# A change to a kernel

A Trainium2 kernel in raw Bass for eight cores. Each change is traced through the code before it is run; then its result is given, and at the end why.

## The inputs

From the reference program:

~~~python
D_MODEL = 1024
BATCH = 8
SEQ = 4096
DEPTH = 1
CHUNK = 64
Q_BLOCK = 128
LRU_WIDTH = 512
LRU_BLOCKS = 8
LRU_BLOCK_DIM = LRU_WIDTH // LRU_BLOCKS
CONV_WIDTH = 4
LRU_C = 8.0
MLA_HEADS = 8
QK_NOPE_DIM = 64
QK_ROPE_DIM = 32
V_HEAD_DIM = 64
Q_LORA_RANK = 384
KV_LORA_RANK = 256
ROPE_THETA = 10000.0
MLA_WIDTH = MLA_HEADS * V_HEAD_DIM
D_MIX = LRU_WIDTH + MLA_WIDTH
IN_COLS = 2 * LRU_WIDTH + Q_LORA_RANK + KV_LORA_RANK + QK_ROPE_DIM
D_FF = 2816
EPS = 1e-6
def setup_inputs(seed: int = 0) -> dict:
    key = jax.random.key(seed)
    ks = iter(jax.random.split(key, 40))
    f32 = jnp.float32
    def nrm(shape, fan_in):
        return jax.random.normal(next(ks), shape, f32) * (fan_in ** -0.5)
    def gain(shape):
        return 1.0 + 0.01 * jax.random.normal(next(ks), shape, f32)
    def bias(shape):
        return 0.01 * jax.random.normal(next(ks), shape, f32)
    L = DEPTH
    x = jax.random.normal(next(ks), (BATCH, SEQ, D_MODEL), f32)
    offset = jax.random.randint(next(ks), (BATCH, 1), 0, 65536, dtype=jnp.int32)
    positions = (offset + jnp.arange(SEQ, dtype=jnp.int32)[None, :]).astype(jnp.int32)
    a0 = jax.random.uniform(next(ks), (L, LRU_WIDTH), f32, 0.9, 0.999)
    sa = a0 ** (1.0 / LRU_C)
    lru_lambda = jnp.log(sa) - jnp.log1p(-sa)
    return {
        "x": x,
        "positions": positions,
        "g_ffn1_pre": gain((L, D_MODEL)),
        "g_ffn1_post": gain((L, D_MODEL)),
        "w_ffn1_gate": nrm((L, D_MODEL, D_FF), D_MODEL),
        "w_ffn1_up": nrm((L, D_MODEL, D_FF), D_MODEL),
        "w_ffn1_down": nrm((L, D_FF, D_MODEL), D_FF),
        "g_mix_pre": gain((L, D_MODEL)),
        "g_mix_post": gain((L, D_MODEL)),
        "w_in": nrm((L, D_MODEL, IN_COLS), D_MODEL),
        "conv_w": nrm((L, CONV_WIDTH, LRU_WIDTH), CONV_WIDTH),
        "conv_b": bias((L, LRU_WIDTH)),
        "w_lru_a": nrm((L, LRU_BLOCKS, LRU_BLOCK_DIM, LRU_BLOCK_DIM), LRU_BLOCK_DIM),
        "b_lru_a": bias((L, LRU_WIDTH)),
        "w_lru_x": nrm((L, LRU_BLOCKS, LRU_BLOCK_DIM, LRU_BLOCK_DIM), LRU_BLOCK_DIM),
        "b_lru_x": bias((L, LRU_WIDTH)),
        "lru_lambda": lru_lambda,
        "q_a_norm": gain((L, Q_LORA_RANK)),
        "w_q_b": nrm((L, Q_LORA_RANK, MLA_HEADS * (QK_NOPE_DIM + QK_ROPE_DIM)), Q_LORA_RANK),
        "kv_a_norm": gain((L, KV_LORA_RANK)),
        "w_kv_b": nrm((L, KV_LORA_RANK, MLA_HEADS * (QK_NOPE_DIM + V_HEAD_DIM)), KV_LORA_RANK),
        "w_out": nrm((L, D_MIX, D_MODEL), D_MIX),
        "g_ffn2_pre": gain((L, D_MODEL)),
        "g_ffn2_post": gain((L, D_MODEL)),
        "w_ffn2_gate": nrm((L, D_MODEL, D_FF), D_MODEL),
        "w_ffn2_up": nrm((L, D_MODEL, D_FF), D_MODEL),
        "w_ffn2_down": nrm((L, D_FF, D_MODEL), D_FF),
    }
~~~

## The kernel

This version passes the check below. Parts that the changes do not touch are left out, as marked.

~~~python
import math
from contextlib import ExitStack
import numpy as np
import concourse.bass as bass
import concourse.mybir as mybir
from concourse.bass_utils import run_bass_kernel_spmd
F32 = mybir.dt.float32
BF16 = mybir.dt.bfloat16
I32 = mybir.dt.int32
AF = mybir.ActivationFunctionType
ALU = mybir.AluOpType
D = 1024
S = 4096
T = 512
NT = S // T
# ... lines 16 to 30 left out
PI_CL = float(np.float32(3.1415925))
NF = 2 * NT
# ... lines 33 to 39 stand in the diff
    out = [(("pre", 0), 8)]
    for n in range(NT):
        if n > 0:
            out.append((("prem", n - 1), 8))
        if n < NT - 1:
            out.append((("pre", n + 1), 8))
# ... lines 46 to 48 left out
    out += [(("prem", NT - 1), 8), (("postm", 0), 8), (("q", NT - 1), 3), (("kv", NT - 1), 2), (("pre", NT), 8)]
    for n in range(NT, NF):
        if n < NF - 1:
            out += [(("postm", n - 7), 8), (("pre", n + 1), 8)]
# ... lines 53 to 62 left out
def norm_before(m):
    small = m[0] in ("q", "kv")
    same = [x for x in NORM if (x[0] == m[0] if small else x[0] not in ("q", "kv"))]
# ... lines 66 to 74 stand in the diff
    if kind == "postm":
        return NT + i if i < 2 else 7 + 2 * i
    return 2 * i - 6 if i < NF - 1 else 23
def attention_steps():
    out = {}
    for a in range(1, NT):
# ... lines 81 to 83 left out
        total = 32 * (a + 1) + LAG
        done = 0
        for k, slot in enumerate(slots):
            upto = total * sum(weight[:k + 1]) // sum(weight)
            out[slot] = (a, done, upto)
# ... lines 89 to 94 stand in the diff
    if v == 9:
        return range(32, 32 + LAG)
    return range(0)
def pre_units(i, v):
# ... lines 99 to 105 stand in the diff
    if v == 23:
        out.append(("ss", "q", i))
# ... lines 108 to 126 left out
def active(n, s):
    out = []
    if 0 <= n - 2 < NT and SLOTS + s < TAIL:
        out.append((n - 2, SLOTS + s))
    if 0 <= n - 1 < NT and s < TAIL:
        out.append((n - 1, s))
    return out
def unit_order():
    out = [(("ss", "pre", 0), (3, 4, 5, 6))]
    def put(banks, *keys):
        out.extend((key, banks) for key in keys)
    def put_attention(banks, a, t):
        nkc = 4 * (a + 1)
        if t < 8 * nkc:
            put(banks, ("s", a, t))
        if t >= LAG and (t - LAG) % nkc == 0:
            h = (t - LAG) // nkc
            put((2, 7) if a == 0 else (6 + h % 2,), ("pv", a, h))
    for n in range(NT):
        for s in range(SLOTS):
            put((0, 1, 2), *([("g", n, s), ("u", n, s)] if s < 22 else [("d", n, s - 22)]))
            for i, v in active(n, s):
                put((3, 4, 5, 6, 7), *pre_units(i, v))
            if s == 20 and n < NT - 1:
                put((3, 4, 5, 6, 7), ("ss", "pre", n + 1))
# ... lines 152 to 169 stand in the diff
            if n == NT:
                put(banks, *lru_units(NT - 1, s))
            if s == 2 and n > NT:
                put(banks, ("ss", "post", n - 1))
            if n < NF - 1:
                if 8 <= s < 12:
                    put(banks, ("w", n - 7, 2 * (s - 8)), ("w", n - 7, 2 * (s - 8) + 1))
                if s == 13:
                    put(banks, ("ss", "postm", n - 7))
                if s == 22:
                    put(banks, ("ss", "pre", n + 1))
# ... lines 181 to 210 left out
def build():
# ... lines 212 to 229 left out
    outT = nc.dram_tensor("outT", [D, S], F32, kind="ExternalOutput").ap()
# ... lines 231 to 243 left out
    x3, h13, h23, out3 = [t.rearrange("(c p) t -> p c t", p=128) for t in (xT, h1, h2, outT)]
    with ExitStack() as es:
# ... lines 246 to 249 left out
        def sems(name, n):
            return [sem("%s%d" % (name, k)) for k in range(n)]
# ... lines 252 to 266 left out
        def f32(o, n):
            return AR[:, o:o + 2 * n].bitcast(F32)
        def chunks16(o, n):
            return [b16(o + k * T, T) for k in range(n)]
        def chunks32(o, n):
            return [f32(o + 2 * k * T, T) for k in range(n)]
        HID = chunks16(0, 22)
        XN = chunks16(11264, 8)
        HF = chunks32(15360, 8)
        SG = chunks32(23552, 2)
        SQ = chunks16(25600, 8)
        RS = f32(29696, T)
        XR = [f32(30720, T), f32(101888, T), f32(102912, T)]
        RING = [b16(32256 + 2048 * q, 2048) for q in range(4)]
# ... lines 281 to 286 stand in the diff
        KTS = chunks16(57344, 2)
        KRS = b16(58368, T)
# ... lines 289 to 297 left out
        GL = chunks32(83456, 2)
# ... lines 299 to 315 left out
        ATT0, ATT1 = 0, 93696
        def qt(a):
# ... lines 318 to 325 stand in the diff
            return b16((ATT1 if a else 8192) + T * c, T)
        def values_and_ones(kc, h):
# ... lines 328 to 332 left out
        d_vec, d_bd, d_pw, d_tbl = sem("d_vec"), sem("d_bd"), sem("d_pw"), sem("d_tbl")
        d_w0 = sems("d_wa", 8)
# ... lines 335 to 340 stand in the diff
        d_o = sems("d_o", 8)
        d_pos = sems("d_pos", 2)
        d_tb = sems("d_tb", 2)
        d_qts = sems("d_qts", 4)
        d_kts = sems("d_kts", 2)
        d_krs = sem("d_krs")
        d_vs = sems("d_vs", 2)
        d_yls = sems("d_yls", 2)
        d_yl7 = sems("d_yl7", 2)
        d_kv = sems("d_kv", 2)
        d_q = sems("d_q", 2)
# ... lines 352 to 356 left out
        s_xn = sem("s_xn")
        s_xm = sem("s_xm")
        s_fn = sem("s_fn")
        s_h = sem("s_h")
# ... lines 361 to 378 left out
        s_y = sem("s_y")
# ... lines 380 to 392 left out
        s_rc = sem("s_rc")
# ... lines 394 to 446 left out
        def residual_of(kind, i):
            if kind == "post" and i < NT:
                return x3, h13, i
            if kind == "postm":
                return h13, h23, i
            return h23, out3, i - NT
        with nc.Block() as block:
            @block.sync
# ... lines 455 to 465 stand in the diff
                def load_last_input_again(c):
                    e.wait_ge(s_u, 22 * NT)
                    if c >= 5:
                        e.wait_ge(s_h, 8 * (NT - 1) + c - 4)
                    e.dma_start(out=XR7[c % 5], in_=x3[:, c, (NT - 1) * T:NT * T]).then_inc(d_xr7[c], 16)
                def load_residual(kind, i, c):
# ... lines 472 to 474 left out
                    if k >= 3:
                        e.wait_ge(s_h, 8 * q + c - 2)
                    elif k == 0:
                        e.wait_ge(s_ss, NORM[("kv", NT - 2)] + 1)
                        e.wait_ge(s_h, 8 * NT)
                    if kind == "postm":
                        e.wait_ge(d_o[c], 16 * (finish_no("post", i) + 1))
                    else:
                        e.wait_ge(d_o[c], 16 * (finish_no("postm", i - NT) + 1))
                    e.dma_start(out=XR[k % 3], in_=src[:, c, ti * T:ti * T + T]).then_inc(d_xr[k % 3], 16)
                def store(kind, i, c):
                    _, dst, ti = residual_of(kind, i)
                    e.wait_ge(s_h, 8 * finish_no(kind, i) + c + 1)
                    e.dma_start(out=dst[:, c, ti * T:ti * T + T], in_=HF[c]).then_inc(d_o[c], 16)
                    if kind == "post" and i < NT:
                        if i < NT - 2:
                            load_input(i + 2, c)
                        elif i == NT - 1 and c + 5 < 8:
                            load_last_input_again(c + 5)
                    elif c + 3 < 8:
                        load_residual(kind, i, c + 3)
# ... lines 496 to 526 left out
                def load_pos(b):
                    for k in (0, 1):
                        t0 = (2 * b + k) * T
                        e.dma_start(out=ROPE_X[b % 2][64 * k:64 * k + 64, :].bitcast(I32), in_=pos[0:1, t0:t0 + T].partition_broadcast(64)).then_inc(d_pos[b % 2], 16)
                def store_table(b):
                    e.wait_ge(s_tab, 2 * b + 2)
                    for k in (0, 1):
                        t0 = (2 * b + k) * T
                        e.dma_start(out=ropeT[:, t0:t0 + T], in_=ROPE_X[b % 2][64 * k:64 * k + 64, :]).then_inc(d_tb[b % 2], 16)
                def load_table(i):
                    if i == 0:
                        e.wait_ge(d_tb[0], 64)
                        e.wait_ge(d_tb[1], 64)
                    else:
# ... lines 541 to 548 stand in the diff
                for c in range(8):
                    load_input(0, c)
                load_pos(0)
# ... lines 552 to 558 stand in the diff
                        b = (6, 8, 16, 18).index(k)
                        store_table(b)
# ... lines 561 to 569 stand in the diff
                        for i, v in active(n, s):
                            first_part(i, v)
                        if n < NT - 1 and 23 <= s < 25:
                            for c in range(4 * (s - 23), 4 * (s - 23) + 4):
                                load_input_again(n, c)
                        if n == NT - 1 and s == 23:
# ... lines 576 to 592 stand in the diff
                        load_blocks(BLOCK[slot_block(n, s)] + 3)
                        c, w = divmod(SLOTS * (n - NT) + s - 12, 6)
# ... lines 595 to 597 left out
                        if n > NT:
# ... lines 599 to 602 left out
                            if 5 <= s < 9:
                                store("post", n - 1, 2 * (s - 5))
                                store("post", n - 1, 2 * (s - 5) + 1)
# ... lines 606 to 623 left out
            def _(e):
# ... lines 625 to 634 left out
                def first_part(i, v):
                    if v == 26:
# ... lines 637 to 640 left out
                        e.tensor_tensor(out=KRS[64:96, :], in0=ta[64:96, :], in1=tb[64:96, :], op=ALU.add).then_inc(s_kra, 1)
                        e.wait_ge(s_kra, i + 1)
                        e.dma_start(out=KRd[i, :, :], in_=KRS[64:96, :]).then_inc(d_krs, 16)
                    if 28 <= v < 32:
                        for h in (2 * (v - 28), 2 * (v - 28) + 1):
# ... lines 646 to 649 left out
                            e.tensor_tensor(out=QTS[h % 4][64:96, :], in0=ta[64:96, :], in1=tb[64:96, :], op=ALU.add).then_inc(s_qr, 1)
# ... lines 651 to 699 left out
                for c in range(8):
                    e.wait_ge(d_hi[c], 16)
# ... lines 702 to 712 left out
                for n in range(1, NT):
                    for s in range(SLOTS):
# ... lines 715 to 722 left out
                        if n == NT - 1 and s == 14:
                            e.wait_ge(s_h, 8 * (NT - 1))
# ... lines 725 to 729 left out
                for v in range(TAIL):
                    if v == 0:
                        e.wait_ge(s_dn, 16 * NT)
# ... lines 733 to 739 stand in the diff
                        load_keys(1)
                        load_queries(1, 0)
# ... lines 742 to 753 left out
            def _(e):
# ... lines 755 to 789 left out
                def value(a, t):
                    nkc = 4 * (a + 1)
# ... lines 792 to 796 left out
                    e.matmul(ps[0:96, qlo:T], lhsT=values_and_ones(kc, h), rhs=pt(a, t)[:, qlo:T], start=kc == 0, stop=kc == nkc - 1).then_inc(s_pv, 1)
# ... lines 798 to 802 left out
                def main(n, s):
                    a, t0, t1 = ATT.get((n, s), (0, 0, 0))
                    t = t0
                    if s < 22:
                        Wv = wait_block(("gu", n, s))
                        for half in (0, 1):
                            ps = take(("gu"[half], n, s))
                            for kc in range(8):
                                if s == 0 and half == 0:
                                    e.wait_ge(s_xn, 8 * n + kc + 1)
# ... lines 813 to 878 left out
                def project_out(a, c):
# ... lines 880 to 884 left out
                    for kc in range(8):
                        if c == 0 and kc >= 4:
                            e.wait_ge(s_y, 8 * a + 2 * (kc - 4) + 2)
# ... lines 888 to 892 left out
                sum_up("pre", 0)
                for n in range(NT):
                    for s in range(SLOTS):
# ... lines 896 to 899 left out
                        for i, v in active(n, s):
                            units(i, pre_units(i, v))
                        if s == 20 and n < NT - 1:
                            sum_up("pre", n + 1)
# ... lines 904 to 917 stand in the diff
                        main(n, s)
# ... lines 919 to 922 left out
                        if n < NF - 1:
# ... lines 924 to 926 left out
                            if s == 13:
                                sum_up("postm", n - 7)
# ... lines 929 to 932 left out
            def _(e):
                ac = Chain()
                def square(m, c, src):
                    if c == 0 and m == ("q", NT - 1):
                        e.wait_ge(s_hid, 22 * NT)
                    elif c == 0 and norm_before(m) is not None:
                        e.wait_ge(s_ss, NORM[norm_before(m)] + 1)
                    e.activation(out=squares(m)[c], in_=src, func=AF.Square).then_inc(s_sq, 1)
                def rstd(m, n, dst):
                    k = NORM[m]
                    ps = bank(("ss", m[0], m[1]))
                    e.wait_ge(s_ss, k + 1)
                    e.activation(out=dst, in_=ps, func=AF.Ln, scale=1.0 / n, bias=EPS).then_inc(s_ac, ac.tick())
                    e.wait_ge(s_ac, ac.n)
                    e.activation(out=dst, in_=dst, func=AF.Exp, scale=-0.5).then_inc(s_rs, 1)
# ... lines 948 to 956 left out
                def down_out(n, c):
# ... lines 958 to 962 left out
                    elif n < NF - 1:
                        e.wait_ge(s_xn, 8 * (n + 1) + c + 1)
                        e.wait_ge(d_o[c], 16 * (finish_no("postm", n - 7) + 1))
# ... lines 966 to 968 left out
                def mixer_out(a, c):
# ... lines 970 to 973 left out
                    elif a == 1:
                        e.wait_ge(s_xn, 8 * NT + 8)
                        e.wait_ge(d_o[c], 16 * (finish_no("postm", 0) + 1))
                    else:
                        e.wait_ge(d_o[c], 16 * (finish_no("post", a + 6) + 1))
                    evacuate(("w", a, c), ("postm", a), c)
                def prob(a, t):
# ... lines 981 to 985 left out
                    if G >= 4:
# ... lines 987 to 996 stand in the diff
                def probs(a, t0, t1):
                    nkc = 4 * (a + 1)
# ... lines 999 to 1005 stand in the diff
                    if v == 0:
                        down_out(i, 7)
# ... lines 1008 to 1017 stand in the diff
                        c = v - 19
# ... lines 1019 to 1022 left out
                        square(("q", i), c, bank(("p", i, c)))
# ... lines 1024 to 1091 left out
                for c in range(8):
                    e.wait_ge(d_hi[c], 16)
# ... lines 1094 to 1100 left out
                for n in range(NT):
                    for s in range(SLOTS):
# ... lines 1103 to 1108 left out
                        for i, v in active(n, s):
                            first_part(i, v)
                        if n == 0 and s in (6, 8):
                            sines(s // 2 - 1)
# ... lines 1113 to 1120 stand in the diff
                                else:
                                    e.wait_ge(s_xn, 8)
                                rstd(("pre", n + 1), 1024, RS)
                        if s >= 23:
                            down_out(n, s - 23)
                for v in range(TAIL):
                    if v == 1:
# ... lines 1128 to 1147 stand in the diff
                for n in range(NT, NF):
                    for s in range(SLOTS):
                        a, t0, t1 = ATT.get((n, s), (0, 0, 0))
                        if s < 22:
# ... lines 1152 to 1157 stand in the diff
                            e.wait_ge(s_hid, J - 1)
                            e.activation(out=SG[J % 2], in_=bank(("g", n, s)), func=AF.Tanh, scale=0.5).then_inc(s_si, 1)
                            if n == NT:
# ... lines 1161 to 1169 stand in the diff
                        if n < NF - 1:
                            if 8 <= s < 12:
                                mixer_out(n - 7, 2 * (s - 8))
                                mixer_out(n - 7, 2 * (s - 8) + 1)
                            if s == 15:
                                if n == NT:
                                    e.wait_ge(s_xn, 8 * n + 8)
                                else:
                                    e.wait_ge(s_fn, 8 * finish_no("post", n - 1) + 8)
                                rstd(("postm", n - 7), 1024, RS)
                            if 17 <= s < 21:
                                for c in (2 * (s - 17), 2 * (s - 17) + 1):
                                    e.wait_ge(s_h, 8 * finish_no("postm", n - 7) + c + 1)
                                    square(("pre", n + 1), c, HF[c])
                            if s == 23:
                                e.wait_ge(s_fn, 8 * finish_no("postm", n - 7) + 8)
# ... lines 1186 to 1194 left out
            def _(e):
                vc = Chain()
                def constants():
# ... lines 1198 to 1214 left out
                    e.tensor_scalar(out=Q_, in0=E_, scalar1=2.0, scalar2=None, op0=ALU.add).then_inc(s_vc, vc.tick())
# ... lines 1216 to 1222 left out
                    for kk in (11, 9, 7, 5, 3, 1):
# ... lines 1224 to 1226 left out
                        e.tensor_scalar(out=P_, in0=P_, scalar1=1.0 / kk, scalar2=None, op0=ALU.add).then_inc(s_vc, vc.tick())
# ... lines 1228 to 1231 left out
                    e.scalar_tensor_tensor(out=P_, in0=P_, scalar=2.0, in1=Q_, op0=ALU.mult, op1=ALU.add).then_inc(s_vc, vc.tick())
# ... lines 1233 to 1236 left out
                def add(m, j):
                    A, B = squares(m)[2 * j], squares(m)[2 * j + 1]
# ... lines 1239 to 1245 stand in the diff
                    for c in range(c0, c1):
                        g = (0 if n < NT else 32) + c
                        e.scalar_tensor_tensor(out=XN[c], in0=H[c], scalar=VEC[:, g:g + 1], in1=RS, op0=ALU.mult, op1=ALU.mult).then_inc(s_xn, 1)
                def finish(kind, i, c):
                    q = finish_no(kind, i)
                    g = (8 if kind == "postm" else 0 if i < NT else 16) + c
                    if kind == "post" and i == NT - 1:
                        res, landed, count = XR7[c % 5], d_xr7[c], 1
                    elif kind == "post" and i < NT:
                        res, landed, count = HI[c], d_hi[c], residual_load(i) + 1
                    else:
                        k = 8 * (q - NT) + c
                        res, landed, count = XR[k % 3], d_xr[k % 3], k // 3 + 1
                    if c == 0:
                        e.wait_ge(s_rs, NORM[(kind, i)] + 1)
                    e.scalar_tensor_tensor(out=HF[c], in0=HF[c], scalar=GP[:, g:g + 1], in1=RS, op0=ALU.mult, op1=ALU.mult).then_inc(s_fn, 1)
                    e.wait_ge(s_fn, 8 * q + c + 1)
                    e.wait_ge(landed, 16 * count)
                    e.tensor_tensor(out=HF[c], in0=HF[c], in1=res, op=ALU.add).then_inc(s_h, 1)
                def angles(b):
# ... lines 1266 to 1271 left out
                    e.tensor_scalar(out=K, in0=X, scalar1=1.0 / TWO_PI, scalar2=MAGIC, op0=ALU.mult, op1=ALU.add).then_inc(s_vc, vc.tick())
                    e.wait_ge(s_vc, vc.n)
                    e.tensor_scalar(out=K, in0=K, scalar1=MAGIC, scalar2=None, op0=ALU.subtract).then_inc(s_vc, vc.tick())
                    for c in (C1, C2, C3):
                        e.wait_ge(s_vc, vc.n)
                        e.scalar_tensor_tensor(out=X, in0=K, scalar=-c, in1=X, op0=ALU.mult, op1=ALU.add).then_inc(s_vc, vc.tick())
                    e.wait_ge(s_vc, vc.n)
                    e.tensor_scalar(out=X, in0=X, scalar1=PI_CL, scalar2=-PI_CL, op0=ALU.min, op1=ALU.max).then_inc(s_ang, 1)
                def cosines(b):
# ... lines 1281 to 1284 left out
                    e.tensor_scalar(out=X[0:32, :], in0=K[0:32, :], scalar1=-2.0, scalar2=1.0, op0=ALU.mult, op1=ALU.add)
                    e.tensor_scalar(out=X[64:96, :], in0=K[64:96, :], scalar1=-2.0, scalar2=1.0, op0=ALU.mult, op1=ALU.add).then_inc(s_tab, 1)
                def first_part(i, v):
# ... lines 1288 to 1298 stand in the diff
                        for c in range(8):
                            e.scalar_tensor_tensor(out=XM[c], in0=HF[c], scalar=VEC[:, 16 + c:17 + c], in1=RS, op0=ALU.mult, op1=ALU.mult).then_inc(s_xm, 1)
                    if v == 21:
                        add(("q", i), 0)
                    if v == 24:
                        add(("kv", i), 0)
# ... lines 1305 to 1334 left out
                def lru_step(i, c, k):
# ... lines 1336 to 1339 left out
                    elif k == 2:
                        e.wait_ge(s_xl, q + 1)
                        e.tensor_copy(out=HALO[:, 3 * c:3 * c + 3], in_=XL[b][:, T:T + 3])
                        e.tensor_scalar(out=CV[b], in0=XL[b][:, 0:T], scalar1=VEC[:, 53 + c:54 + c], scalar2=VEC[:, 69 + c:70 + c], op0=ALU.mult, op1=ALU.add).then_inc(s_vc, vc.tick())
# ... lines 1344 to 1350 left out
                    elif k == 7:
                        e.wait_ge(s_th, q + 1)
                        e.tensor_scalar(out=RR[b], in0=RR[b], scalar1=0.5, scalar2=0.5, op0=ALU.mult, op1=ALU.add)
                        e.tensor_scalar(out=II[b], in0=II[b], scalar1=0.5, scalar2=0.5, op0=ALU.mult, op1=ALU.add).then_inc(s_sig, 1)
                    elif k == 9:
                        e.wait_ge(s_ea, q + 1)
                        e.scalar_tensor_tensor(out=RR[b], in0=RR[b], scalar=1.0, in1=AA[b], op0=ALU.add, op1=ALU.mult).then_inc(s_vc, vc.tick())
                        e.wait_ge(s_vc, vc.n)
                        e.tensor_scalar(out=AA[b], in0=RR[b], scalar1=1.0, scalar2=None, op0=ALU.add).then_inc(s_vc, vc.tick())
                        e.wait_ge(s_vc, vc.n)
                        e.scalar_tensor_tensor(out=RR[b], in0=RR[b], scalar=2.0, in1=RR[b], op0=ALU.add, op1=ALU.mult).then_inc(s_em, 1)
                    elif k == 11:
# ... lines 1363 to 1367 left out
                        e.tensor_tensor_scan(out=CV[b], data0=AA[b], data1=II[b], initial=HS[:, c:c + 1], op0=ALU.mult, op1=ALU.add).then_inc(s_vc, vc.tick())
# ... lines 1369 to 1371 left out
                        e.tensor_tensor(out=CVB[b], in0=CV[b], in1=GL[b], op=ALU.mult).then_inc(s_yl, 1)
                def normalise(a, h):
# ... lines 1374 to 1392 stand in the diff
                    e.tensor_tensor(out=Y[o + 32:o + 64, :], in0=ps[num + 32:num + 64, :], in1=R, op=ALU.mult).then_inc(s_y, 1)
                def normalise_steps(a, steps):
                    nkc = 4 * (a + 1)
                    for t in steps:
                        if t >= LAG and (t - LAG) % nkc == nkc - 1:
                            normalise(a, (t - LAG) // nkc)
                e.memset(ONES[:], 1.0).then_inc(s_const, 1)
                for j in range(4):
                    add(("pre", 0), j)
# ... lines 1402 to 1406 left out
                for n in range(NT):
                    for s in range(SLOTS):
# ... lines 1409 to 1417 left out
                        if n == 0:
                            if s in (1, 2, 8, 9):
                                cosines((1, 2, 8, 9).index(s))
                            if s in (4, 6):
                                angles(s // 2)
                        if n < NT - 1:
                            if 16 <= s < 20:
                                add(("pre", n + 1), s - 16)
                            if s == 22:
                                normed(n + 1, 0, 8)
                        if s in (25, 27, 29):
# ... lines 1429 to 1445 stand in the diff
                        if s < 22:
# ... lines 1447 to 1450 left out
                            e.scalar_tensor_tensor(out=SG[J % 2], in0=SG[J % 2], scalar=1.0, in1=bank(("g", n, s)), op0=ALU.add, op1=ALU.mult).then_inc(s_sg, 1)
# ... lines 1452 to 1457 stand in the diff
                        if n > NT:
                            if s == 1:
                                add(("post", n - 1), 3)
                            if 4 <= s < 8:
                                finish("post", n - 1, 2 * (s - 4))
                                finish("post", n - 1, 2 * (s - 4) + 1)
                        if n < NF - 1:
                            if 9 <= s < 13:
                                add(("postm", n - 7), s - 9)
                            if 16 <= s < 20:
                                finish("postm", n - 7, 2 * (s - 16))
                                finish("postm", n - 7, 2 * (s - 16) + 1)
                            if 18 <= s < 22:
                                add(("pre", n + 1), s - 18)
                            if s == 23:
# ... lines 1473 to 1480 stand in the diff
    return nc
def _lhsT_tiles(Wm):
    K, M = Wm.shape
    return Wm.reshape(K // 128, 128, M).transpose(1, 0, 2)
def pack_weights(inp):
    f32 = np.float32
    out = {}
    for f, pre in ((1, "w_ffn1"), (2, "w_ffn2")):
        Wg = np.asarray(inp[pre + "_gate"][0], f32)
        Wu = np.asarray(inp[pre + "_up"][0], f32)
        Wd = np.asarray(inp[pre + "_down"][0], f32)
# ... lines 1492 to 1530 left out
    def put(col, v):
        v = np.asarray(v, f32).reshape(-1, 128)
        vec[:, col:col + v.shape[0]] = v.T
# ... lines 1534 to 1572 left out
~~~

## The check

Each version is built for the chip and then run in the instruction-level simulator with its race detector on. The run must end, and the outputs must be finite and agree with the reference within bounds. A version can fail by a data race, a semaphore race, a deadlock, NaN or inf, wrong values, a read of memory that it has not written, or a refusal by the build. The simulator fills memory that was never written with NaN and refuses most reads of bytes that still belong to an earlier tile.

## Change 1, to the kernel above

~~~diff
--- before.py
+++ after.py
@@ -33,7 +33,6 @@
 SLOTS = 30
 TAIL = 48
 LAG = 3
-ACT_REC = 5
 def pairs_before(a):
     return 16 * a * (a + 1)
 def norm_order():
@@ -66,9 +65,9 @@
     k = same.index(m)
     return same[k - 1] if k > 0 else None
 def input_load(n):
-    return max(0, 2 * n - 1)
+    return max(0, 2 * n - 3)
 def residual_load(i):
-    return 2 * i + 2
+    return 2 * i
 def finish_no(kind, i):
     if kind == "post" and i < NT:
         return i
@@ -89,6 +88,7 @@
             done = upto
     return out
 ATT = attention_steps()
+ACT_HEADS = [(0, 1), (0, 3), (0, 5), (0, 7)] + [(1, h) for h in range(8)]
 def tail_steps(v):
     if 1 <= v < 9:
         return range(4 * (v - 1), 4 * v)
@@ -99,7 +99,7 @@
     out = []
     if v == 2:
         out.append(("ss", "post", i))
-    if v == 14:
+    if v == (14 if i < NT - 1 else 10):
         out.append(("ss", "prem", i))
     if 18 <= v < 24:
         out.append(("p", i, v - 18))
@@ -152,18 +152,19 @@
     for v in range(TAIL):
         for t in tail_steps(v):
             put_attention((0, 1), 0, t)
-        if v in (17, 18):
-            put((0, 1, 2), *(("w", 0, c) for c in range(4 * (v - 17), 4 * (v - 17) + 4)))
-        if v == 22:
+        if v in (13, 14):
+            put((0, 1, 2), *(("w", 0, c) for c in range(4 * (v - 13), 4 * (v - 13) + 4)))
+        if v == 17:
             put((0, 1, 2), ("ss", "postm", 0))
-        if v == 29:
+        if v == 27:
             put((0, 1, 2), ("ss", "pre", NT))
-        for i, w in active(NT, v):
+        for i, w in reversed(active(NT, v)):
             put((3, 4, 5, 6), *pre_units(i, w))
     for n in range(NT, NF):
         for s in range(SLOTS):
             a, t0, t1 = ATT.get((n, s), (0, 0, 0))
-            banks = (0, 1, 2) if t1 > t0 else (0, 1, 2, 3, 4, 5)
+            near = t1 > t0 or (s in (20, 21) and (n, 22) in ATT)
+            banks = (0, 1, 2) if near else (0, 1, 2, 3, 4, 5)
             put(banks, *([("g", n, s), ("u", n, s)] if s < 22 else [("d", n, s - 22)]))
             for t in range(t0, t1):
                 put_attention((3, 4, 5), a, t)
@@ -281,6 +282,7 @@
         XR7 = chunks32(11264, 4) + [XR[0]]
         RING0 = RING + [b16(67072 + 2048 * q, 2048) for q in range(4)]
         HI = chunks32(40448, 8)
+        X1 = chunks32(48640, 8)
         WLAT = b16(48640, 6144)
         QN = chunks16(54784, 3)
         KVN = chunks16(56320, 2)
@@ -318,8 +320,8 @@
             return b16(ATT1 if a else ATT0, 4096).rearrange("p (h t) -> p h t", h=8)
         def pt(a, k):
             return b16((ATT1 if a else ATT0) + 4096 + T * (k % 4), T)
-        def rec(a):
-            return f32((ATT1 if a else ATT0) + 2048, T)[96:128, :]
+        def rec(a, h):
+            return f32((ATT1 if a else ATT0) + 2048 + 1024 * (h % 2), T)[96:128, :]
         def ym(a, c):
             return b16((ATT1 if a else ATT0) + 6144 + T * c, T)
         def yl(a, c):
@@ -335,6 +337,7 @@
         d_wb = sems("d_wb", 8)
         d_w = sems("d_w", 4)
         d_cv = sems("d_cv", 4)
+        d_x1 = sems("d_x1", 8)
         d_hi = sems("d_hi", 8)
         d_xr7 = sems("d_xr7", 8)
         d_xr = sems("d_xr", 3)
@@ -455,11 +458,12 @@
             def _(e):
                 loaded = 0
                 def load_input(n, c):
+                    if n > 1:
+                        e.wait_ge(s_h, 8 * (n - 2) + c + 1)
                     if n == 1:
-                        e.wait_ge(s_xn, c + 1)
-                    elif n > 1:
-                        e.wait_ge(s_h, 8 * (n - 2) + c + 1)
-                    e.dma_start(out=HI[c], in_=x3[:, c, n * T:n * T + T]).then_inc(d_hi[c], 16)
+                        e.dma_start(out=X1[c], in_=x3[:, c, T:2 * T]).then_inc(d_x1[c], 16)
+                    else:
+                        e.dma_start(out=HI[c], in_=x3[:, c, n * T:n * T + T]).then_inc(d_hi[c], 16)
                 def load_input_again(i, c):
                     e.wait_ge(s_xn, 8 * (i + 1) + c + 1)
                     e.dma_start(out=HI[c], in_=x3[:, c, i * T:i * T + T]).then_inc(d_hi[c], 16)
@@ -541,8 +545,11 @@
                         e.wait_ge(s_qm, 8 * i)
                     e.dma_start(out=TBL[64:128, :], in_=ropeT[:, i * T:i * T + T]).then_inc(d_tbl, 16)
                 def first_part(i, v):
-                    if 5 <= v < 13:
+                    if i < NT - 1 and 5 <= v < 13:
                         store("post", i, v - 5)
+                    elif i == NT - 1 and 5 <= v < 9:
+                        store("post", i, 2 * (v - 5))
+                        store("post", i, 2 * (v - 5) + 1)
                     if v == 20:
                         load_table(i)
                 e.dma_start(out=VEC[:], in_=vecs[:, :]).then_inc(d_vec, 16)
@@ -552,7 +559,7 @@
                 load_pos(1)
                 for k in range(38):
                     store_block(k)
-                    if k == 3:
+                    if k == 10:
                         for c in range(8):
                             load_input(1, c)
                     if k in (6, 8, 16, 18):
@@ -561,9 +568,6 @@
                         if b < 2:
                             e.wait_ge(d_tb[b], 32)
                             load_pos(b + 2)
-                    if k == 31:
-                        for c in range(8):
-                            load_input_again(0, c)
                 for n in range(1, NT):
                     for s in range(SLOTS):
                         load_blocks(BLOCK[slot_block(n, s)] + 3)
@@ -576,17 +580,17 @@
                             for c in range(5):
                                 load_last_input_again(c)
                 for v in range(TAIL):
-                    if v in (17, 18):
-                        for q in (2 * (v - 17), 2 * (v - 17) + 1):
+                    if v in (13, 14):
+                        for q in (2 * (v - 13), 2 * (v - 13) + 1):
                             load_blocks(BLOCK[("wo", 0, q)] + 3)
-                    if v == 20:
+                    if v == 15:
                         load_residual("postm", 0, 0)
                         load_residual("postm", 0, 1)
                         load_residual("postm", 0, 2)
-                    if 25 <= v < 29:
-                        store("postm", 0, 2 * (v - 25))
-                        store("postm", 0, 2 * (v - 25) + 1)
-                    for i, w in active(NT, v):
+                    if 20 <= v < 24:
+                        store("postm", 0, 2 * (v - 20))
+                        store("postm", 0, 2 * (v - 20) + 1)
+                    for i, w in reversed(active(NT, v)):
                         first_part(i, w)
                 for n in range(NT, NF):
                     for s in range(SLOTS):
@@ -733,7 +737,7 @@
                         load_queries(0, 0)
                         load_queries(0, 4)
                         load_yl(0)
-                    for i, w in active(NT, v):
+                    for i, w in reversed(active(NT, v)):
                         first_part(i, w)
                     if v == 40:
                         e.wait_ge(s_vo, 4 * NT)
@@ -904,14 +908,14 @@
                 for v in range(TAIL):
                     for t in tail_steps(v):
                         attention(0, t)
-                    if v in (17, 18):
-                        for c in range(4 * (v - 17), 4 * (v - 17) + 4):
+                    if v in (13, 14):
+                        for c in range(4 * (v - 13), 4 * (v - 13) + 4):
                             project_out(0, c)
-                    if v == 22:
+                    if v == 17:
                         sum_up("postm", 0)
-                    if v == 29:
+                    if v == 27:
                         sum_up("pre", NT)
-                    for i, w in active(NT, v):
+                    for i, w in reversed(active(NT, v)):
                         units(i, pre_units(i, w))
                 for n in range(NT, NF):
                     for s in range(SLOTS):
@@ -987,10 +991,10 @@
                         e.wait_ge(s_pv, G - 3)
                     e.activation(out=pt(a, t)[:, qlo:T], in_=ps[:, qlo:T], func=AF.Exp, scale=SCALE).then_inc(s_p, 1)
                 def invert(a, h):
-                    R, den = rec(a), 64 if h % 2 == 0 else 0
+                    R, den = rec(a, h), 64 if h % 2 == 0 else 0
                     e.wait_ge(s_pv, pairs_before(a) + (h + 1) * 4 * (a + 1))
-                    if 8 * a + h > 0:
-                        e.wait_ge(s_y, 8 * a + h)
+                    if 8 * a + h > 1:
+                        e.wait_ge(s_y, 8 * a + h - 1)
                     e.activation(out=R, in_=bank(("pv", a, h))[den:den + 32, :], func=AF.Ln).then_inc(s_ac, ac.tick())
                     e.wait_ge(s_ac, ac.n)
                     e.activation(out=R, in_=R, func=AF.Exp, scale=-1.0).then_inc(s_rc, 1)
@@ -999,7 +1003,7 @@
                     for t in range(t0, t1):
                         if t < 8 * nkc:
                             prob(a, t)
-                        if a < ACT_REC and t >= LAG and (t - LAG) % nkc == nkc - 1:
+                        if t >= LAG and (t - LAG) % nkc == nkc - 1 and (a, (t - LAG) // nkc) in ACT_HEADS:
                             invert(a, (t - LAG) // nkc)
                 def first_part(i, v):
                     n = i + 1
@@ -1008,10 +1012,14 @@
                     if v == 3:
                         e.wait_ge(s_xn, 8 * min(i + 2, NT))
                         rstd(("post", i), 1024, RS)
-                    if 5 <= v < 13:
+                    if i < NT - 1 and 5 <= v < 13:
                         e.wait_ge(s_h, 8 * i + v - 4)
                         square(("prem", i), v - 5, HF[v - 5])
-                    if v == 15:
+                    elif i == NT - 1 and 5 <= v < 9:
+                        for c in (2 * (v - 5), 2 * (v - 5) + 1):
+                            e.wait_ge(s_h, 8 * i + c + 1)
+                            square(("prem", i), c, HF[c])
+                    if v == (15 if i < NT - 1 else 11):
                         e.wait_ge(s_fn, 8 * i + 8)
                         rstd(("prem", i), 1024, RS)
                     if 19 <= v < 22:
@@ -1113,8 +1121,11 @@
                         if n < NT - 1:
                             if 15 <= s < 19:
                                 for c in (2 * (s - 15), 2 * (s - 15) + 1):
-                                    e.wait_ge(d_hi[c], 16 * (input_load(n + 1) + 1))
-                                    square(("pre", n + 1), c, HI[c])
+                                    if n == 0:
+                                        e.wait_ge(d_x1[c], 16)
+                                    else:
+                                        e.wait_ge(d_hi[c], 16 * (input_load(n + 1) + 1))
+                                    square(("pre", n + 1), c, X1[c] if n == 0 else HI[c])
                             if s == 21:
                                 if n > 0:
                                     e.wait_ge(s_xm, 8 * n)
@@ -1128,20 +1139,20 @@
                         e.wait_ge(s_dn, 16 * NT)
                     steps = tail_steps(v)
                     probs(0, steps.start, steps.stop)
-                    if v in (17, 18):
-                        for c in range(4 * (v - 17), 4 * (v - 17) + 4):
+                    if v in (13, 14):
+                        for c in range(4 * (v - 13), 4 * (v - 13) + 4):
                             mixer_out(0, c)
-                    if v == 23:
+                    if v == 18:
                         e.wait_ge(s_xm, 8 * NT)
                         rstd(("postm", 0), 1024, RS)
-                    if 24 <= v < 28:
-                        for c in (2 * (v - 24), 2 * (v - 24) + 1):
+                    if v in (24, 25):
+                        for c in range(4 * (v - 24), 4 * (v - 24) + 4):
                             e.wait_ge(s_h, 8 * finish_no("postm", 0) + c + 1)
                             square(("pre", NT), c, HF[c])
-                    if v == 30:
+                    if v == 28:
                         e.wait_ge(s_fn, 8 * finish_no("postm", 0) + 8)
                         rstd(("pre", NT), 1024, RS)
-                    for i, w in active(NT, v):
+                    for i, w in reversed(active(NT, v)):
                         first_part(i, w)
                 for b in range(4):
                     e.wait_ge(d_qts[b], 16 * 2 * NT)
@@ -1152,6 +1163,9 @@
                             J = 22 * n + s
                             if s == 0 and n > NT:
                                 down_out(n - 1, 7)
+                            if s == 3 and n > NT:
+                                e.wait_ge(s_xn, 8 * n + 8)
+                                rstd(("post", n - 1), 1024, RS)
                             half = t0 + 8 * (t1 - t0) // 16
                             probs(a, t0, half)
                             e.wait_ge(s_g, J + 1)
@@ -1161,9 +1175,6 @@
                                 for c in range(4):
                                     lru_step(NT - 1, c, s - 6 * c)
                             probs(a, half, t1)
-                            if s == 3 and n > NT:
-                                e.wait_ge(s_xn, 8 * n + 8)
-                                rstd(("post", n - 1), 1024, RS)
                         elif n == NT:
                             for c in range(4):
                                 lru_step(NT - 1, c, s - 6 * c)
@@ -1239,7 +1250,7 @@
                     e.wait_ge(s_sq, SQ0[m] + 2 * j + 2)
                     e.tensor_tensor(out=A, in0=A, in1=B, op=ALU.add).then_inc(s_add, 1)
                 def normed(n, c0, c1):
-                    H = HI if n < NT else HF
+                    H = X1 if n == 1 else HI if n < NT else HF
                     e.wait_ge(s_rs, NORM[("pre", n)] + 1)
                     if n > 0:
                         e.wait_ge(s_u, 22 * n)
@@ -1288,11 +1299,16 @@
                     n = i + 1
                     if v == 1:
                         add(("post", i), 3)
-                    if 4 <= v < 12:
+                    if i < NT - 1 and 4 <= v < 12:
                         finish("post", i, v - 4)
-                    if v in (7, 9, 11, 13):
+                    elif i == NT - 1 and 4 <= v < 8:
+                        finish("post", i, 2 * (v - 4))
+                        finish("post", i, 2 * (v - 4) + 1)
+                    if i < NT - 1 and v in (7, 9, 11, 13):
                         add(("prem", i), (v - 7) // 2)
-                    if v == 16:
+                    elif i == NT - 1 and 6 <= v < 10:
+                        add(("prem", i), v - 6)
+                    if v == (16 if i < NT - 1 else 12):
                         e.wait_ge(s_rs, NORM[("prem", i)] + 1)
                         if i > 0:
                             e.wait_ge(s_wg, 4 * i)
@@ -1374,19 +1390,20 @@
                     nkc = 4 * (a + 1)
                     hh = 8 * a + h
                     ps = bank(("pv", a, h))
-                    if a < ACT_REC:
-                        e.wait_ge(s_rc, hh + 1)
+                    if (a, h) in ACT_HEADS:
+                        e.wait_ge(s_rc, ACT_HEADS.index((a, h)) + 1)
                     else:
                         e.wait_ge(s_pv, pairs_before(a) + (h + 1) * nkc)
-                        e.wait_ge(s_y, hh)
+                        if hh > 1:
+                            e.wait_ge(s_y, hh - 1)
                     if h == 0 and a == 1:
                         for b in (0, 1):
                             e.wait_ge(d_vs[b], 16 * 2 * NT)
                     elif h == 0 and a > 1:
                         e.wait_ge(s_wo, 8 * a)
-                    R, Y = rec(a), ym(a, h // 2)
+                    R, Y = rec(a, h), ym(a, h // 2)
                     den, num, o = (64, 0, 0) if h % 2 == 0 else (0, 32, 64)
-                    if a >= ACT_REC:
+                    if (a, h) not in ACT_HEADS:
                         e.reciprocal(out=R, in_=ps[den:den + 32, :]).then_inc(s_vc, vc.tick())
                         e.wait_ge(s_vc, vc.n)
                     e.tensor_tensor(out=Y[o:o + 32, :], in0=ps[num:num + 32, :], in1=R, op=ALU.mult)
@@ -1429,17 +1446,18 @@
                             add(("post", n), (s - 25) // 2)
                 for v in range(TAIL):
                     normalise_steps(0, tail_steps(v))
-                    if v in (18, 19):
-                        add(("postm", 0), 2 * (v - 18))
-                        add(("postm", 0), 2 * (v - 18) + 1)
-                    if 24 <= v < 28:
-                        finish("postm", 0, 2 * (v - 24))
-                        finish("postm", 0, 2 * (v - 24) + 1)
-                    if 25 <= v < 29:
-                        add(("pre", NT), v - 25)
-                    if v == 31:
+                    if v in (14, 15):
+                        add(("postm", 0), 2 * (v - 14))
+                        add(("postm", 0), 2 * (v - 14) + 1)
+                    if 19 <= v < 23:
+                        finish("postm", 0, 2 * (v - 19))
+                        finish("postm", 0, 2 * (v - 19) + 1)
+                    if v in (25, 26):
+                        add(("pre", NT), 2 * (v - 25))
+                        add(("pre", NT), 2 * (v - 25) + 1)
+                    if v == 29:
                         normed(NT, 0, 8)
-                    for i, w in active(NT, v):
+                    for i, w in reversed(active(NT, v)):
                         first_part(i, w)
                 for n in range(NT, NF):
                     for s in range(SLOTS):
@@ -1452,6 +1470,9 @@
                             e.wait_ge(s_sg, J - 22 * NT + 1)
                             e.wait_ge(s_u, J + 1)
                             e.scalar_tensor_tensor(out=HID[s], in0=SG[J % 2], scalar=0.5, in1=bank(("u", n, s)), op0=ALU.mult, op1=ALU.mult).then_inc(s_hid, 1)
+                        a, t0, t1 = ATT.get((n, s), (0, 0, 0))
+                        if s < 22:
+                            normalise_steps(a, range(t0, t1))
                         if n == NT:
                             for c in range(4):
                                 lru_step(NT - 1, c, s - 6 * c)
@@ -1473,8 +1494,8 @@
                                 normed(n + 1, 0, 8)
                         if s in (25, 27, 29):
                             add(("post", n), (s - 25) // 2)
-                        a, t0, t1 = ATT.get((n, s), (0, 0, 0))
-                        normalise_steps(a, range(t0, t1))
+                        if s >= 22:
+                            normalise_steps(a, range(t0, t1))
                 add(("post", NF - 1), 3)
                 for c in range(8):
                     finish("post", NF - 1, c)
~~~

### Trace

1. The diff, hunk by hunk.
   - `ACT_REC` goes and `ACT_HEADS` comes.
   - `input_load`/`residual_load` are renumbered (`d_hi`).
   - Unit `("ss","prem",7)` moves from v=14 to 10.
   - `unit_order` tail: wo at 13/14, postm at 17, pre NT at 27, `reversed(active)`; bank set `near`.
   - `X1` at 48640 and sems `d_x1`; `load_input(1)` goes there at k=10, and the k==31 reload goes.
   - `rec(a, h)` has two buffers; the waits on `s_y` loosen by one.
   - Tile 7's finish, store, squares and adds go two per step, and its XM write moves from v=16 to 12.
   - Tail steps shift on sync, PE, ACT and DVE; gpsimd is only reversed.
   - The ACT `rstd(("post", n-1))` at s=3 goes ahead of the probs.
   - DVE `normalise_steps` for s<22 goes ahead of the LRU step.

2. HI counts. Load 0 is tile 0, no longer overwritten, so `residual_load(0)`=0 gives the wait 16*1. After `s_h >= c+1`, `load_input(2)` is load 1; `input_load(2)`=1. At n=1, s=23 `load_input_again(1)` is load 2; `residual_load(1)`=2. Then tile 3 is load 3, again(2) load 4, and last, tile 7 is load 11 (2*7-3) and again(6) load 12 (2*6). Each overwrite waits on `s_h` or `s_xn` of a reader that is ordered after the previous load. The counts agree.

3. X1. Its extent is 48640 + 8*1024 = 56832 elements, over WLAT (48640 to 54784), QN (to 56320) and KVN[0]. Tile 1's squares wait `d_x1[c] >= 16` and read `X1[c]`; `normed(1)` takes `H = X1` and follows through `s_rs`. The residual of tile 1 reads HI, load 2, as counted. Nothing else reads X1. Is WLAT filled before `normed(1)` at n=0, s=22? Its load stands in left-out lines, so neither order can be shown. The first latent unit printed is `18 <= v < 24` for tile 0, at n=1, s=18, and QN and KVN are products of it, so no printed user touches the bytes in n=0.

4. Does the X1 load need a wait? It is the region's first printed write, in a queue that has passed `store_table` at k=6 and 8. Its first consumers, ACT's squares, are at s=15 to 18 and hold for `d_x1`. No printed reader predates it.

5. rec. Head h uses elements 2048+1024*(h%2), 1024 long, rows 96:128, ending at 4096; PT starts at 4096. Queries occupy the same columns in rows below 96 by the 0:96 shapes. `invert` waits `s_y >= hh-1`: for hh=3 that is 2, set when head 1's second multiply completes, the last reader of buffer 1. For hh=8 (a=1, h=0) it is 7, head 6, same parity. The DVE branch uses the same count. Overwriting is ordered.

6. `s_rc`. ACT increments in the order (0,1),(0,3),(0,5),(0,7),(1,0)...(1,7), the order of t. `normalise` waits index+1: (0,1) waits 1, (0,7) waits 4, (1,7) waits 12. Even heads of a=0 take `reciprocal` on DVE after `s_pv`, PSUM to SBUF, which the Trainium skill's PSUM page permits VectorE to read. `s_y` still rises once per head.

7. Reversal. `active(NT, v)` lists tile 6 at step 30+v (v<18), then tile 7 at v. All five engines and `unit_order` reverse, so bank order and issue order remain the same list.

8. Tile 7 in the tail. DVE finishes chunks 0,1 at v=4 up to 6,7 at v=7. Chunk 5 at v=6 needs `load_last_input_again(5)`, issued behind `store(0)` at sync v=5, whose `s_h` 57 comes at DVE v=4. Chunk 7 at v=7 needs store(2) at v=6. ACT squares in pairs at v=5..8, DVE adds j=0..3 at 6..9, PE sums at 10, ACT rstd at 11, DVE XM at 12. Each producer precedes its consumer.

9. XM write at v=12 also waits `s_wg >= 4*i` = 28, the last gate product of tile 6, which is now at step 42 rather than 46. Can this be a cycle? The printed LRU steps run k=0..11, channels 6 apart; filling 48 steps puts channel 3 at steps 36 to 47, so step 42 is k=6. `s_wg`'s unit is in left-out lines. If it stood at k of 7 or more, PE would first have to pass `project_out(0)` at v=13, and DVE would be held. XL is read at k=2 and tanh results at k=7, so the x projection sits early; a companion projection early too would satisfy the wait. Undecided by printed lines.

10. Norm order. The list is prem 7, postm 0, q 7, kv 7, pre 8. PE sums: v=10, 17, 23 (q), kv hidden, 27. kv's squares end at v=23 by `c = v - 19`, and its add is at 24, so a sum at 25 or 26 fits ahead of 27. DVE adds: 6..9, 14..15, 21 on, 24, 25..26; pre 8's come after kv's. ACT squares of pre 8 begin at 24, after kv's.

11. postm 0. `load_residual` at sync v=15 waits `s_h >= 64`, met at DVE v=7. mixer_out at v=13/14, adds 14/15, sum 17, rstd 18, finish 19..22, stores 20..23. Finish of chunk 3 at v=20 needs the load behind store(0) at sync v=20, released by DVE v=19; chunk 5 at 21 needs store(2), same v=21, released by DVE v=20. No loop.

12. ACT s=3: rstd now precedes the probs; `s_ss` comes from PE s=2 and `s_xn` from the preceding tile, both earlier. DVE normalise before the LRU step waits on `s_rc`, which ACT's `invert` raises after its wait on `s_pv` of the same slot; unit order puts attention ahead of `lru_units`, so PE does not need that later DVE step. `near` only narrows bank choice.

13. Weighing. Every printed count closes. Two places rest on left-out lines: the WLAT fill against X1 (a race if early) and `s_wg` at step 42 (a hang if late). The riskiest new access is the X1 load over WLAT; the `d_x1` wait closes its reads, and the printed WLAT use is in n=1. With no fault shown, a pass is likelier than not, a hang next.

Verdict before the run: it passes the check (chance of passing: 62 in 100).

### Result

The version passed the check. It also gave the right result on a Trainium2 chip.

## Why change 1 passed

A near version deadlocked:

~~~text
DeadlockException: Deadlock detected!
simulate(): machine quiescent with 5 timeline(s) still parked — deadlock:
  Core 0: ACT waits for DVE, DVE waits for PE, PE waits for ACT.
  Core 0: ACT is stuck at I-25766 (EventSemaphore, just before kernel.py:959): s_xn (Sem189) is 88 and must be >= 89. DVE I-32480 (TensorScalarPtr, kernel.py:1259) would add 1, but comes 9 instructions after I-32471, where DVE is stuck; 39 more instructions would add to it.
[cut]
~~~

From that version to this one:

~~~diff
--- before.py
+++ after.py
@@ -1472,5 +1472,6 @@
                             e.scalar_tensor_tensor(out=HID[s], in0=SG[J % 2], scalar=0.5, in1=bank(("u", n, s)), op0=ALU.mult, op1=ALU.mult).then_inc(s_hid, 1)
                         a, t0, t1 = ATT.get((n, s), (0, 0, 0))
-                        normalise_steps(a, range(t0, t1))
+                        if s < 22:
+                            normalise_steps(a, range(t0, t1))
                         if n == NT:
                             for c in range(4):
@@ -1494,4 +1495,6 @@
                         if s in (25, 27, 29):
                             add(("post", n), (s - 25) // 2)
+                        if s >= 22:
+                            normalise_steps(a, range(t0, t1))
                 add(("post", NF - 1), 3)
                 for c in range(8):
~~~

The change moves DVE's `normalise_steps` forward, ahead of other DVE work in the slot, and a normalise can wait on PE through `s_pv`. The place most likely to break is the end of a tile, where `normed(n + 1, 0, 8)` runs at `s == 23`, and ACT's `down_out` waits `e.wait_ge(s_xn, 8 * (n + 1) + c + 1)`. The near version moved the normalise for every slot, so it stood before `normed`. Its message fits n = 10, c = 0: ACT needs 8 * 11 + 1 = 89 while `s_xn` is 88 (eleven tiles of 8). The increment to 89 is DVE I-32480, nine instructions after I-32471, where DVE is stuck waiting for PE, and PE waits for ACT.

PE's own wait is cut from the message; likely it lacks ACT output from later in ACT's order.

This version keeps `if s >= 22: normalise_steps(...)` after `normed`, as the passing kernel did with its single call at the end of the slot. For s < 22 the early place is safe against ACT's later waits because ACT issues `probs(a, half, t1)` before them in the slot. At `n == NT` ACT's `lru_step` stands ahead of that call, and the lines with its waits are left out; there the pass, not the printed code, shows that the order holds.

The rule comes from the code and message: in-order engines must not put a wait on PE before the increment that ACT, and so PE, needs before PE can supply what that wait waits for.

The trace in hindsight. Reached a pass, but not through the line that decides it. Step 12 comes nearest: it tests the early normalise for s < 22 and rests on attention preceding `lru_units`, which is so for PE; it leaves out that ACT's `lru_step` at `n == NT` stands ahead of `probs(a, half, t1)`. It never asks why s >= 22 stays behind `normed(n + 1, 0, 8)`, the placement whose absence deadlocked. One clause of step 1 is wrong: tile 7's adds go one per step, by `add(("prem", i), v - 6)`, as step 8 has it; only its finish, store and squares go two per step. Nothing in the verdict rests on that clause.

Step 9's channel 3 "at steps 36 to 47" is a guess; the LRU schedule of tile 6 is not printed. Step 10's "kv's squares end at v=23 by `c = v - 19`" rests on left-out lines: the printed square there is q's, at v 19 to 21. Steps 3 and 4 also rest on left-out lines. The pass settles, in the simulator, the open doubts about `s_wg` at step 42 and the WLAT fill against X1.

To carry over. When a wait-bearing block is moved earlier on an in-order engine, list for every slot range the increments it now precedes, and check whether another engine needs one of them before it can supply what the moved block waits for.
